# A change to a kernel

A Trainium2 kernel in raw Bass. Each change is traced through the code before it is run; then its result is given, and at the end why.

## The inputs

From the reference program:

~~~python
D_MODEL = 2048
BATCH = 1
SEQ = 1024
DEPTH = 1
DEC_BATCH = 8
DEC_SEQ = 4
PAST_LEN = 8192
PAGE_SIZE = 128
ML_H = 4
ML_W = D_MODEL // 2
ML_DH = ML_W // ML_H
SA_H = 4
SA_W = D_MODEL // 4
SA_DH = SA_W // SA_H
MEM_H = 4
MEM_W = D_MODEL // 4
MEM_DH = MEM_W // MEM_H
MIX_W = ML_W + SA_W + MEM_W
IDX_H = 8
IDX_D = 64
IDX_SCALE = (IDX_H * IDX_D) ** -0.5
TOPK_MAX = 256
N_MEM = 256
CHUNK = 64
Q_BLOCK = 128
ROPE_THETA = 10000.0
EPS = 1e-6
F32 = jnp.float32
IN_SPLITS = (
    ('ml_q', ML_W), ('ml_k', ML_W), ('ml_v', ML_W), ('ml_o', ML_W), ('ml_z', ML_W),
    ('ml_i', ML_H), ('ml_f', ML_H),
    ('sa_q', SA_W), ('sa_k', SA_W), ('sa_v', SA_W), ('sa_z', SA_W),
    ('idx_q', IDX_H * IDX_D), ('idx_k', IDX_D), ('idx_w', IDX_H),
    ('mem_q', MEM_W), ('mem_z', MEM_W),
)
IN_W = sum(w for _, w in IN_SPLITS)
kernel_name = 'hymba_mlstm_dsa_memory_decode_step'
_drawn_inputs = setup_inputs
def setup_inputs(seed: int = 0) -> dict:
    key = jax.random.key(seed)
    ks = jax.random.split(key, 24)
    n_pages = PAST_LEN // PAGE_SIZE
    n_used = DEC_BATCH * n_pages
    n_pool = n_used + (n_used + 3) // 4
    def nrm(k, shape, s=1.0):
        return s * jax.random.normal(k, shape, F32)
    page_table = jax.random.permutation(ks[10], n_pool)[:n_used].reshape(DEC_BATCH, n_pages).astype(jnp.int32)
    b_gates = jnp.concatenate([nrm(ks[14], (DEPTH, ML_H), 0.1), 3.0 + nrm(ks[15], (DEPTH, ML_H), 0.5)], axis=-1)
    return {
        'x_prompt': nrm(ks[0], (BATCH, SEQ, D_MODEL)),
        'x_sample': nrm(ks[1], (DEC_BATCH, DEC_SEQ, D_MODEL)),
        'state_mlstm_C': nrm(ks[2], (DEPTH, DEC_BATCH, ML_H, ML_DH, ML_DH), 0.05),
        'state_mlstm_n': nrm(ks[3], (DEPTH, DEC_BATCH, ML_H, ML_DH), 0.5),
        'state_mlstm_m': nrm(ks[4], (DEPTH, DEC_BATCH, ML_H)),
        'cache_k': nrm(ks[5], (DEPTH, n_pool, PAGE_SIZE, SA_H, SA_DH)),
        'cache_v': nrm(ks[6], (DEPTH, n_pool, PAGE_SIZE, SA_H, SA_DH)),
        'cache_kidx': nrm(ks[7], (DEPTH, n_pool, PAGE_SIZE, IDX_D)),
        'cache_mem_k': nrm(ks[8], (DEPTH, DEC_BATCH, N_MEM, MEM_H, MEM_DH)),
        'cache_mem_v': nrm(ks[9], (DEPTH, DEC_BATCH, N_MEM, MEM_H, MEM_DH)),
        'page_table': page_table,
        'mem_prompt': nrm(ks[11], (BATCH, N_MEM, D_MODEL)),
        'g_pre': 1.0 + nrm(ks[12], (DEPTH, D_MODEL), 0.05),
        'w_in': nrm(ks[13], (DEPTH, D_MODEL, IN_W), D_MODEL ** -0.5),
        'b_gates': b_gates,
        'g_head': 1.0 + nrm(ks[16], (DEPTH, ML_W), 0.05),
        'w_mem_k': nrm(ks[17], (DEPTH, D_MODEL, MEM_W), D_MODEL ** -0.5),
        'w_mem_v': nrm(ks[18], (DEPTH, D_MODEL, MEM_W), D_MODEL ** -0.5),
        'g_mem': 1.0 + nrm(ks[19], (DEPTH, D_MODEL), 0.05),
        'w_out': nrm(ks[20], (DEPTH, MIX_W, D_MODEL), MIX_W ** -0.5),
        'g_post': 1.0 + nrm(ks[21], (DEPTH, D_MODEL), 0.05),
    }
def setup_inputs(seed=0):
    import zlib
    import numpy as np
    out = dict(_drawn_inputs(seed))
    spreads = {}
    factors = {}
    for name, (base, spread) in spreads.items():
        noise = np.random.default_rng([zlib.crc32(name.encode()), seed]).standard_normal(out[name].shape)
        drawn = base * np.exp(spread * noise) if base else spread * noise
        out[name] = jnp.asarray(drawn.astype(out[name].dtype))
    for name, factor in factors.items():
        out[name] = (out[name] * factor).astype(out[name].dtype)
    return out
~~~

## The kernel

This version passes the check below. Parts that the changes do not touch are left out, as marked.

~~~python
import math
from contextlib import ExitStack
import numpy as np
import concourse.bass as bass
from concourse import mybir
F32 = mybir.dt.float32
I32 = mybir.dt.int32
U32 = mybir.dt.uint32
ALU = mybir.AluOpType
ACT = mybir.ActivationFunctionType
AX = mybir.AxisListType.X
P = 128
# ... lines 13 to 15 left out
DEC_B, DEC_T = 8, 4
NS = DEC_B * DEC_T
TOK = SEQ + NS
QT = SEQ // P
ML_H, ML_D = 4, 256
ML_W = ML_H * ML_D
CHUNK = P
NCH = SEQ // CHUNK
H, DH = 4, 128
# ... lines 25 to 28 left out
TOPK = 256
PAGE, N_PAGES, N_POOL = 128, 64, 640
PAST = PAGE * N_PAGES
# ... lines 32 to 36 left out
C_SK, C_SV, C_SZ, C_IQ = (C_SQ + HW * j for j in range(1, 5))
# ... lines 38 to 44 left out
T_Q, T_K, T_MQ, T_IQ, T_IK, T_SLOTS = 0, 4, 8, 12, 16, 17
NEG = -3.0e38
TAKEN = -3.3e38
class Order:
# ... lines 49 to 55 left out
    def then(self):
        self.eng.wait_ge(self.sem, self.total if self.i is None else self.i * self.per + self.total)
    def then_plain(self):
        self.then()
        self.eng.sem_inc(self.passed, 1)
    def step(self, ins):
        self(ins)
        self.then()
    def loop(self, n, per):
        with self.eng.Fori(0, n) as i:
            begin, self.i, self.per = self.total, i, per
            yield i
            assert self.total - begin == per, (self.total - begin, per)
            self.i = None
        self.total = begin + per * n
class Program:
    def __init__(self, nc, ins, outs):
        self.nc, self.ins, self.outs = nc, ins, outs
# ... lines 74 to 79 left out
    def queue_sems(self, name, n):
        return [self.outer.enter_context(self.nc.semaphore(f"{name}{j}")) for j in range(n)]
# ... lines 82 to 92 left out
    def sb(self, name, shape, dt=F32, at=None):
        return (at or self.outer).enter_context(self.nc.sbuf_tensor(name, shape, dt))
    def ps(self, name, shape, at, dt=F32):
        return at.enter_context(self.nc.psum_tensor(name, shape, dt))
    def scratch(self, name, shape, dt=F32):
        return self.nc.dram_tensor(name, shape, dt, kind="Internal").ap()
# ... lines 99 to 109 left out
def normalise(k):
    nc, ins = k.nc, k.ins
# ... lines 112 to 117 left out
    with ExitStack() as st:
# ... lines 119 to 123 left out
        ss = k.sb("ss", [P, 2], at=st)
# ... lines 125 to 130 left out
        def place(n, u, i, what):
# ... lines 132 to 138 left out
        def _(sp):
            sp.dma_start(k.ident[:], ins["ident"][:, :]).then_inc(gains, 16)
            sp.dma_start(gpre[:], ins["g_pre"][0:1, :].partition_broadcast(P)).then_inc(gains, 16)
            sp.dma_start(gmem[:], ins["g_mem"][0:1, :].partition_broadcast(P)).then_inc(gains, 16)
            for n, u, i, what in pairs(sp, QT, *rest):
                r = rows(what)
                src = {None: None, 0: ins["mem_prompt"][0:P, :], 1: ins["mem_prompt"][P:2 * P, :],
                       2: ins["x_sample"][:, :]}[what]
                if what is None:
                    src = ins["x_prompt"][bass.ds(n * P, P), :]
                sp.wait_ge(x_free, n + 1)
                sp.dma_start(xin[0:r, u, :], src).then_inc(k.x_loaded[u], 16)
        @block.scalar
        def _(act):
            for n, u, i, what in pairs(act, QT, *rest):
# ... lines 154 to 157 left out
                nc.scalar.activation(junk[0:r, :], xin[0:r, u, :], ACT.Square,
                                     accum_out=ss[0:r, u:u + 1]).then_inc(squares, 1)
# ... lines 160 to 174 left out
        def _(dve):
# ... lines 176 to 178 left out
            for n, u, i, what in pairs(dve, QT, *rest):
# ... lines 180 to 182 left out
                nc.vector.tensor_scalar(ms[0:r, u:u + 1], ss[0:r, u:u + 1], 1.0 / D, EPS, ALU.mult,
                                        ALU.add).then_inc(meaned, 1)
# ... lines 185 to 214 left out
class Projection:
    def __init__(self, k, tag, n_blocks, width, col0):
# ... lines 217 to 220 left out
        self.done = k.sem(f"bank_ready_{tag}")
# ... lines 222 to 225 left out
    def quarter(self, j):
        step = -(-self.w // 4)
# ... lines 228 to 252 left out
    def sync(self, sp, before_last=lambda: None):
# ... lines 254 to 265 left out
    def scalar(self, act, *segments):
# ... lines 267 to 269 left out
        first = 0
# ... lines 271 to 276 left out
    def evacuate(self, act, i, function):
        per = 2 * N_TILES
        for m in range(per):
            r = self.rows(m % N_TILES)[1]
            j = m % P_BANKS
            act.wait_ge(self.done, i * per + m + 1)
# ... lines 283 to 295 left out
    def tensor(self, pe):
        k = self.k
        per = 2 * N_TILES
        with pe.Fori(0, self.n // 2) as i:
            for u in range(2):
                pe.wait_ge(self.loaded[u], i * 32 + 32)
                for t in range(N_TILES):
# ... lines 303 to 316 left out
                    last.then_inc(self.done, 1)
                pe.wait_ge(self.done, i * per + N_TILES * (u + 1))
                pe.sem_inc(self.free, 1)
class Gates:
    def __init__(self, k, st):
        S = k.sem
        T = lambda name, shape: k.sb("gate_" + name, shape, F32, at=st)
        self.k = k
        self.loaded, self.steps, self.acted, self.ready, self.order, self.stored = (
            S("gates_loaded"), S("gate_steps"), S("gate_act"), S("gate_rows_ready"), S("gate_order"), S("gates_stored"))
        self.tables = [T(n, [ML_H, TOK]) for n in ("i", "f", "lf", "b", "m", "t", "rst", "isf")]
        self.small = [T("bias", [ML_H, 2])] + [T(n, [ML_H, 16]) for n in ("m0", "mp", "mn", "bl", "dk")]
    def load(self, sp):
        k, ins, g_in = self.k, self.k.ins, self.loaded
        gi, gf, _, _, _, _, rst, isf = self.tables
        bg, m0, *_ = self.small
        for c, dst in ((C_I, gi), (C_F, gf)):
            sp.dma_start(dst[:, :], k.proj[:, c:c + ML_H].rearrange("t h -> h t")).then_inc(g_in, 16)
        sp.dma_start(bg[:, :], ins["b_gates"][0:1, :].rearrange("o (g h) -> (o h) g", g=2)).then_inc(g_in, 16)
        sp.dma_start(m0[:, 0:DEC_B], ins["state_mlstm_m"].rearrange("b h -> h b")).then_inc(g_in, 16)
        sp.dma_start(rst[:, :], ins["not_first"][0:1, :].partition_broadcast(ML_H)).then_inc(g_in, 16)
        sp.dma_start(isf[:, :], ins["dec_first"][0:1, :].partition_broadcast(ML_H)).then_inc(g_in, 16)
# ... lines 339 to 362 left out
    def vector(self, dve):
        nc, g_abs, g_act, g_in, g_order = self.k.nc, self.steps, self.acted, self.loaded, self.ready
        order = Order(dve, self.order)
# ... lines 366 to 375 left out
        nc.vector.tensor_scalar(t1[:], t1[:], 1.0, None, ALU.add).then_inc(g_abs, 1)
# ... lines 377 to 388 left out
        for (x, cs, n), (y, _, _) in zip(chunks(mm), chunks(bb)):
# ... lines 390 to 400 left out
        for (x, cs, n), (y, _, _), (z, _, _), (w, _, _) in zip(chunks(lf), chunks(bb), chunks(gi), chunks(gf)):
# ... lines 402 to 409 left out
    nc, ins, outs = k.nc, k.ins, k.outs
# ... lines 411 to 465 left out
def rotate(k):
    nc, ins, outs = k.nc, k.ins, k.outs
# ... lines 468 to 476 left out
    with ExitStack() as st:
# ... lines 478 to 480 left out
        cs = k.sb("rot_cs", [P, 2, 2, DH // 2], at=st)
# ... lines 482 to 492 left out
        def _(sp):
            sp.dma_start(outs["prompt_v"][:, :], k.proj[0:SEQ, C_SV:C_SV + HW]).then_inc(vstored, 16)
            sp.dma_start(outs["sample_v"][:, :], k.proj[SEQ:TOK, C_SV:C_SV + HW]).then_inc(vstored, 16)
            for n, u, i, what in pairs(sp, QT, "sample"):
# ... lines 497 to 500 left out
                for dst, src in ((qk[0:r, u, :, :].rearrange("p h d -> p (h d)"), k.proj[rs, C_SQ:C_SV]),
# ... lines 502 to 505 left out
                    sp.dma_start(dst, src).then_inc(loaded[u], 16)
# ... lines 507 to 575 left out
        def _(act):
# ... lines 577 to 579 left out
            for n, u, i, what in pairs(act, QT, "sample"):
                r0, r = tile(n, what)
                cols = bass.ds(r0, r) if what is None else slice(r0, r0 + r)
# ... lines 583 to 590 left out
                rows = cols if what is None else slice(0, NS)
# ... lines 592 to 602 left out
S_COLS = PAST // 4 + DEC_T
MID = -3.15e38
def select(k):
    nc, ins = k.nc, k.ins
    pr = Projection(k, "b", B_BLOCKS, B_W, 0)
    S = k.sem
    const, wcol_in, small, iws_out = S("select_consts"), S("wcol_loaded"), S("select_small"), S("iws_stored")
    pages = k.queue_sems("pages_loaded", 2)
    pages_turned, kt_a, kt_v = S("pages_turned"), S("keysT_by_act"), S("keysT_by_dve")
    unit_turned, dotted, relu_s, summed = S("unit_turned"), S("unit_dotted"), S("unit_relu"), S("unit_summed")
    qz_ready, s_copied = S("qz_wz_ready"), S("decode_scores_copied")
    ki_in, q_in, q_free = S("kiT_loaded"), k.sems("qiT_loaded", 2), S("qiT_free")
# ... lines 615 to 622 stand in the diff
    k.pti_in, k.dots_s = S("pti_loaded"), S("key_dots_ready")
    UNITS = 32
    with ExitStack() as st:
        bank = [k.ps(f"sbank{j}", [P, 512], st) for j in range(8)]
# ... lines 627 to 633 left out
        relu = k.sb("relu", [P, 4, 512], at=st)
        late = k.sb("late", [P, 2112], at=st)
        iw = k.sb("iw", [P, 6, IDX_H], at=st)
        ktT = k.pout[:, 0:4, :].rearrange("p (u a) (b c) -> p u (a b) c", u=2, c=P)
# ... lines 638 to 648 stand in the diff
        ktn = k.sb("ktn", [P, NS], at=st)
        rn = k.sb("rn", [P, 16], at=st)
        pti = k.sb("pti", [P, 4], I32, at=st)
        ss = k.sb("decode_scores", [P, S_COLS], at=st)
        nbias = k.sb("nbias", [P, DEC_T], at=st)
# ... lines 654 to 673 stand in the diff
            for j in range(2):
                yield j, j, 2 + j, j % 2, 0, None
            with eng.Fori(0, 2) as i:
                for u in range(2):
# ... lines 678 to 680 left out
        def _(sp):
            sp.dma_start(pti[:], ins["page_table"].rearrange("(p b) j -> (b j) p", b=2)).then_inc(k.pti_in, 16)
            for s2 in range(2):
                rows = slice(64 * s2, 64 * s2 + 64)
                for par in range(2):
                    sp.dma_start(qi4[rows, par, :, :], k.headT[64 * par:64 * par + 64, T_IQ:T_IK, SEQ:TOK]
                                 ).then_inc(const, 16)
                sp.dma_start(kiT[rows, :], k.headT[0:IDX_D, T_IK, 0:SEQ]).then_inc(ki_in, 16)
            sp.dma_start(ktn[0:64, :], k.headT[0:IDX_D, T_IK, SEQ:TOK]).then_inc(const, 16)
            sp.dma_start(pick[:, :, :], ins["pick"].rearrange("p (s c) -> p s c", s=2)).then_inc(const, 16)
# ... lines 691 to 714 stand in the diff
            with sp.Fori(0, 2) as i:
                for u in range(2):
                    sp.wait_ge(q_free, i * 2 + u + 1)
                    sp.dma_start(qiT[:, u, :, :], k.headT[:, T_IQ:T_IK, bass.ds(i * 2 * P + (4 + u) * P, P)]
# ... lines 719 to 721 left out
        def _(pool):
            pool.wait_ge(k.pti_in, 16)
            for p in range(4):
                if p >= 2:
                    pool.wait_ge(pages_turned, p - 1)
# ... lines 727 to 734 stand in the diff
                nc.gpsimd.dma_start(k.cand[:, g, :], cidx[rows, :].bitcast(I32)).then_inc(cand_out, 16)
                nc.gpsimd.dma_start(v2[:, TOPK * g:TOPK * (g + 1)], vals[rows, :]).then_inc(vals_in, 16)
            pool.wait_ge(sel_ready, 12)
            tiles = [(0, 0), (1, 0), (2, 0), (3, 0)] + [(t, f) for t in range(4, QT) for f in range(2)]
# ... lines 739 to 759 stand in the diff
                for c in range(4):
                    pool.wait_ge(k_free, i * 4 + c + 1)
                    nc.gpsimd.tensor_copy(kidx[:, c:c + 1], k.rowid[:, bass.ds(i * 4 + c, 1)]).then_inc(kidx_set, 1)
                    if c % 2 == 0:
                        pool.wait_ge(qb_free, i * 2 + c // 2 + 1)
                        nc.gpsimd.dma_start(qb[:, c // 2, :], k.sq[bass.ds(i * 2 + c // 2, 1), :].partition_broadcast(P)
# ... lines 766 to 768 left out
                    nc.gpsimd.indirect_dma_start(
                        out=kg[:, c, :], out_offset=None, in_=ins["cache_k"][:, :],
                        in_offset=bass.IndirectOffsetOnAxis(ap=kidx[:, c:c + 1], axis=0)).then_inc(k_in[c], 16)
# ... lines 772 to 843 left out
        def _(act):
# ... lines 845 to 868 left out
            def silu_of_groups():
                act.wait_ge(accs, 84)
                zslot = [qiT[:, c, :, :].rearrange("p a b -> p (a b)") for c in range(2)]
                with act.Fori(0, QT) as i:
                    places = [k.proj[bass.ds(i * P, P), c:c + HW] for c in (C_SZ, C_MZ)]
# ... lines 874 to 889 left out
        def _(dve):
# ... lines 891 to 895 left out
            order.then()
            for b in range(DEC_B):
                for s2 in range(2):
                    rows = slice(64 * s2, 64 * s2 + 64)
# ... lines 900 to 909 left out
            order.then()
            dve.sem_inc(qz_ready, 1)
            for n in range(UNITS):
                dve.wait_ge(unit_turned, 2 * n + 2)
                if n >= 2:
                    dve.wait_ge(dotted, n - 1)
# ... lines 916 to 933 stand in the diff
                if i is None:
                    qr = qrel[:, 2 * tile + f:2 * tile + f + 1]
                    w = lambda h: iw[:, tile - 2, h:h + 1]
                else:
                    qr = qrel[:, bass.ds(tile * 2 + f, 1)]
                    w = lambda h: iw[:, bass.ds(tile - 2, 1), h:h + 1].rearrange("p a b -> p (a b)")
                nc.vector.tensor_scalar(dst, kpos[:], qr, NEG, ALU.is_gt, ALU.mult).then_inc(biased, 1)
                dve.wait_ge(biased, m + 1)
                for h in range(IDX_H):
# ... lines 943 to 945 left out
                    nc.vector.scalar_tensor_tensor(dst, relu[:, h % 4, :], w(h), dst, ALU.mult,
                                                   ALU.add).then_inc(accs, 1)
            dve.wait_ge(accs, 84)
            for t in range(2):
                nc.vector.tensor_scalar(causal[:, t, :], kpos[:], qrel[:, 2 * t:2 * t + 1], NEG, ALU.is_gt,
                                        ALU.mult).then_inc(sel_ready, 1)
            dve.wait_ge(s_copied, 5)
            for i in order.loop(TOPK // 8, 5):
                order(nc.vector.max(m8s[:], ss[:]))
                order.then_plain()
                order(nc.vector.max_index(c8s[:], m8s[:], ss[:]))
                order(nc.vector.tensor_copy(vals[:, bass.ds(i * 8, 8)], m8s[:]))
                order.then_plain()
# ... lines 959 to 965 stand in the diff
                for j, x in enumerate(spans):
                    order(nc.vector.max(m8[:, j, :], x))
                order.then_plain()
                for j, x in enumerate(spans):
                    order(nc.vector.match_replace(out=x, in_to_replace=m8[:, j, :], in_values=x, imm_value=TAKEN))
                order.then()
# ... lines 972 to 987 stand in the diff
            dve.sem_inc(gc_ready, 1)
            dve.sem_inc(k_free, 4)
            dve.sem_inc(qb_free, 2)
            dve.sem_inc(k.dots_s, 2)
            with dve.Fori(0, 16) as i:
                for c in range(4):
# ... lines 994 to 1000 left out
                    nc.vector.tensor_reduce(
                        k.sck[:, c % 2, bass.ds(i * 8 + 4 * q, 4)],
                        prod[:, c % 2, :].rearrange("p (h d) -> p h d", h=H), AX, ALU.add).then_inc(k.dots_s, 1)
# ... lines 1004 to 1006 left out
class Attention:
# ... lines 1008 to 1011 left out
    def load(self, sp, t, u):
        k, s = self.k, self.s
        rows = bass.ds(t * P + self.t0 * P, P)
# ... lines 1015 to 1019 left out
    def store(self, sp, t, u):
        k, s = self.k, self.s
        sp.wait_ge(s.finished, t * H + (self.tb * H + H))
        sp.dma_start(k.hcat[bass.ds(t * P + self.t0 * P, P), self.co:self.co + HW],
# ... lines 1024 to 1038 left out
        base = self.tb * H
# ... lines 1040 to 1076 left out
    def scalar(self, act):
        k, s, nc, w = self.k, self.s, self.k.nc, self.width
        base = self.tb * H
        with act.Fori(0, self.tiles // 2) as i:
            def weigh(j):
# ... lines 1082 to 1084 left out
                src = k.lg[:, j % 2, 0:w] if self.biased else k.bank[2 * (j % 2)][:, 0:w]
# ... lines 1086 to 1100 left out
        base = self.tb * H
# ... lines 1102 to 1158 left out
def attend(k):
    nc, ins, outs = k.nc, k.ins, k.outs
    S = k.sem
# ... lines 1162 to 1176 left out
    mvd_in, v_in = S("dec_memv_loaded"), k.queue_sems("v_gathered", 32)
# ... lines 1178 to 1181 left out
    with ExitStack() as st:
# ... lines 1183 to 1191 left out
        VR = 32
# ... lines 1193 to 1206 left out
        runs = [Attention(k, s, 0, 4, 512, T_Q, True, C_SZ, ML_W, 0),
# ... lines 1208 to 1212 left out
        def _(sp):
            for t in range(DEC_T):
                for dst, src in ((k.kn4, outs["sample_k"]), (k.vn4, outs["sample_v"])):
                    sp.dma_start(dst[t, :, :, :], src.rearrange("(b t) c -> b t c", t=DEC_T)[:, t:t + 1, :]
                                 .to_broadcast([DEC_B, DEC_T, HW])).then_inc(new_stored, 16)
# ... lines 1218 to 1225 left out
            for dst, src in ((kn, k.kn4), (vn, k.vn4)):
                for t in range(DEC_T):
                    sp.dma_start(dst[:, t, :], src[t].rearrange("b t (h d) -> (b t h) d", h=H)).then_inc(small_in, 16)
# ... lines 1229 to 1253 left out
        def _(pool):
            for c in range(N_B):
# ... lines 1256 to 1259 left out
                nc.gpsimd.indirect_dma_start(
                    out=vg[:, c % VR, :], out_offset=None, in_=ins["cache_v"][:, :],
                    in_offset=bass.IndirectOffsetOnAxis(ap=k.rowid[:, c:c + 1], axis=0)).then_inc(v_in[c % VR], 16)
        @block.tensor
        def _(pe):
# ... lines 1265 to 1310 left out
            pe.wait_ge(mkd_kept, 2 + DEC_B * H)
# ... lines 1312 to 1316 left out
            pe.wait_ge(mvd_in, 16 * DEC_B)
# ... lines 1318 to 1364 left out
        def _(dve):
# ... lines 1366 to 1385 left out
            nbias = nprod[:, 0, 0:DEC_T]
# ... lines 1387 to 1390 left out
            nc.vector.tensor_reduce(stat[:, 0:1], lt[:], AX, ALU.max, negate=True).then_inc(pd_max, 1)
# ... lines 1392 to 1396 left out
            for i in order.loop(DEC_B // 2, 2 * H):
                for n in range(2 * H):
# ... lines 1399 to 1401 left out
                    nc.vector.tensor_copy(
                        pz[:, n % 2, :].rearrange("p (b t h) -> p b t h", t=DEC_T, h=H)[:, bass.ds(i * 2 + u, 1), :, h],
                        mqT[:, h, bass.ds(i * 8 + 4 * u, DEC_T)].unsqueeze(1)).then_inc(qz_ready, 1)
            dve.wait_ge(mdots, 3 + DEC_B * H)
# ... lines 1406 to 1450 left out
O_W = 512
O_B = D // O_W
# ... lines 1453 to 1455 left out
def project_bc(k):
    nc, ins = k.nc, k.ins
    S = k.sem
    w_in, h_in, y_out = k.sems("w_bc_loaded", O_B), k.sems("bc_loaded", 2), k.sems("y_part_stored", O_B)
    k.w_a_in = k.queue_sems("w_a_loaded", O_B)
    turned, kept_a, kept_v, done, copied = (
        S("bc_turned"), S("bcT_by_act"), S("bcT_by_dve"), S("bc_bank_ready"), S("bc_bank_copied"))
    HT = KT // 2
    with ExitStack() as st:
# ... lines 1465 to 1473 left out
        def _(sp):
# ... lines 1475 to 1477 left out
            def weights(dst, first, b, sem):
                cs = slice(b * O_W, (b + 1) * O_W)
# ... lines 1480 to 1503 left out
        def keep(eng, half, t, sem):
            r = rows(t)[1]
            eng.wait_ge(turned, t + 1)
            if t >= 2:
                eng.wait_ge(done, (t - 1) * O_B)
            dst, src = hT[:, t % 2, 4 * half:4 * half + 4, 0:r], turn[2 * (t % 2) + half][:, :, 0:r]
            if half == 0:
                nc.scalar.activation(dst, src, ACT.Copy).then_inc(sem, 1)
            else:
                nc.vector.tensor_copy(dst, src).then_inc(sem, 1)
        @block.scalar
        def _(act):
            keep(act, 0, 0, kept_a)
            for t in range(QT + 1):
                for b in range(O_B if t < QT else 1):
                    act.wait_ge(done, t * O_B + b + 1)
# ... lines 1520 to 1529 left out
        def _(pe):
# ... lines 1531 to 1541 left out
            for t in range(QT):
                pe.wait_ge(kept_a, t + 1)
                pe.wait_ge(kept_v, t + 1)
                for b in range(O_B):
# ... lines 1546 to 1551 left out
                    last.then_inc(done, 1)
# ... lines 1553 to 1561 left out
            last.then_inc(done, 1)
def mix_out(k):
    nc, ins, outs = k.nc, k.ins, k.outs
    S = k.sem
# ... lines 1566 to 1597 left out
    with ExitStack() as st:
        T = lambda name, shape: k.sb("mo_" + name, shape, F32, at=st)
# ... lines 1600 to 1607 left out
        ss, ms = T("out_squares", [P, 2, O_B]), T("out_stats", [P, 2, 2])
# ... lines 1609 to 1616 left out
        small, hjunk, nrow = T("small", [P, 2, 4]), T("hjunk", [P, ML_D]), T("nrow", [2 * ML_H, P])
        r12 = y[0:3 * ML_H, 1, 0:TOK]
        ds, rowd = T("dec_states", [P, 4, 2, V1]), T("dec_rows_everywhere", [P, 2, ML_H, NS])
# ... lines 1620 to 1636 left out
        def _(sp):
            def load(n):
                c, h, r = n // ML_H, n % ML_H, n % 4
                at = slice(c * P, (c + 1) * P)
                for dst, c0 in ((q, C_Q), (kk, C_K), (o, C_O), (z, C_Z)):
                    sp.dma_start(dst[:, r, :], k.proj[at, c0 + h * ML_D:c0 + (h + 1) * ML_D]).then_inc(loaded[r], 16)
# ... lines 1643 to 1654 left out
            sp.dma_start(rowd[:, :, :, :], k.grows[0:2, :, SEQ:TOK].rearrange("(o a) h t -> o a h t", o=1)
                         .partition_broadcast(P)).then_inc(consts_in, 16)
            sp.dma_start(dkb[:, :, :].rearrange("p h c -> p (h c)"),
                         k.gdecay[:, :].rearrange("(o h) c -> o (h c)", o=1).partition_broadcast(P)).then_inc(consts_in, 16)
            sp.dma_start(cmask[:, :], ins["causal"][:, :]).then_inc(consts_in, 16)
            sp.dma_start(gain[:, :], ins["g_head"][0:1, :].partition_broadcast(P)).then_inc(consts_in, 16)
# ... lines 1661 to 1665 left out
            for j in range(4):
                sp.dma_start(ds[:, j, :, 0:ML_D], state_of(ins["state_mlstm_C"], 0, j)).then_inc(d_state_in[j], 16)
# ... lines 1668 to 1670 left out
            sp.dma_start(g[:], ins["g_post"][0:1, :].partition_broadcast(P)).then_inc(g_in, 16)
            for s in slots:
                if s == 0:
                    for h in range(ML_H):
# ... lines 1675 to 1678 left out
                        sp.dma_start(dgain[at, :], ins["g_head"][0:1, hd].partition_broadcast(NS)).then_inc(dg_in, 16)
                        sp.dma_start(demn[at, :], k.grows[3, h:h + 1, SEQ:TOK].rearrange("o t -> t o")).then_inc(dg_in, 16)
                        cs = slice(O_W * h, O_W * (h + 1))
                        sp.dma_start(gq[at, :], ins["g_post"][0:1, cs].partition_broadcast(NS)).then_inc(g_in, 16)
                        sp.dma_start(same_row[at, :].rearrange("p (j q) -> p j q", j=O_B),
                                     ins["ident"][0:NS, 0:NS].unsqueeze(1).to_broadcast([NS, O_B, NS])).then_inc(g_in, 16)
# ... lines 1685 to 1734 left out
            for j in range(4):
                sp.wait_ge(d_stored[j], 16 * DEC_B)
            sp.wait_ge(dec_out, 16 * O_B)
        @block.vector
        def _(dve):
# ... lines 1740 to 1772 left out
            def update(n):
# ... lines 1774 to 1777 left out
                for x in range(2):
                    nc.vector.scalar_tensor_tensor(state[:, h, x, :], state[:, h, x, :], dkb[:, h, c:c + 1],
                                                   kv[x][:, 0:V1], ALU.mult, ALU.add).then_inc(c_done, 1)
# ... lines 1781 to 1783 left out
            def scale(n):
                c, b = n // O_B, n % O_B
                cs = slice(b * O_W, (b + 1) * O_W)
                dve.wait_ge(out_done, n + 1)
                dve.wait_ge(y_in[c % 2], 16 * (c // 2 + 1))
                nc.vector.tensor_tensor(y[:, c % 2, cs], y[:, c % 2, cs], acc[n % 2][:, :], ALU.add).then_inc(scaled, 1)
# ... lines 1790 to 1794 left out
            def final(c):
# ... lines 1796 to 1798 left out
                nc.vector.scalar_tensor_tensor(y[:, c % 2, :], y[:, c % 2, :], ms[:, c % 2, 1:2], xin[:, :], ALU.mult,
                                               ALU.add).then_inc(y_ready, 1)
            def slot_for(m):
# ... lines 1802 to 1809 left out
                nc.vector.tensor_copy(ds[:, h, :, ML_D:V1], nT[:, :, m:m + 1]).then_inc(d_col, 1)
            def bring_forward(m):
# ... lines 1812 to 1815 left out
                for x in range(2):
                    nc.vector.scalar_tensor_tensor(ds[:, h, x, :], ds[:, h, x, :], dkb[:, h, 8 + b:9 + b],
                                                   kv[x][:, 0:V1], ALU.mult, ALU.add).then_inc(d_c, 1)
                dve.wait_ge(d_c, 2 * m + 2)
                nc.vector.tensor_copy(nnT[:, :, m:m + 1], ds[:, h, :, ML_D:V1]).then_inc(d_n, 1)
# ... lines 1821 to 1900 left out
            nc.vector.tensor_tensor(dy[:, :], dy[:, :], acc0[:, :], ALU.add).then_inc(scaled, 1)
# ... lines 1902 to 1905 left out
            nc.vector.tensor_scalar(ms[:, 0, 0:1], acc1[:, 0:1], 1.0 / D, EPS, ALU.mult, ALU.add).then_inc(meaned, 1)
# ... lines 1907 to 1911 left out
        def _(act):
# ... lines 1913 to 1925 left out
            def square(n):
                act.wait_ge(rd_ready, n + 1)
                nc.scalar.activation(hjunk[:, :], num_at[:, 0:ML_D], ACT.Square, scale=small[:, n % 2, 0:1],
                                     accum_out=small[:, n % 2, 1:2]).then_inc(sq_ready, 1)
            def out_square(n):
# ... lines 1931 to 1936 left out
                nc.scalar.activation(junk[:, :], y[:, c % 2, b * O_W:(b + 1) * O_W], ACT.Square,
                                     accum_out=ss[:, c % 2, b:b + 1]).then_inc(squared, 1)
# ... lines 1939 to 1980 left out
            nc.scalar.activation(junk[:, :], dy[:, :], ACT.Square, accum_out=ss[:, 0, 0:1]).then_inc(squared, 1)
        @block.gpsimd
        def _(pool):
            def log_decay(n):
# ... lines 1985 to 1988 left out
                nc.gpsimd.tensor_tensor(ee[:, n % 2, :], rows[:, n % 4, 0, :], cmask[:], ALU.add).then_inc(e_ready, 1)
# ... lines 1990 to 2001 left out
            def root(n):
# ... lines 2003 to 2007 left out
                nc.gpsimd.tensor_tensor(small[:, u, 3:4], small[:, u, 2:3], k.mhalf[:, :], ALU.pow).then_inc(rooted, 1)
            def gain_of(n):
                c, cs = n // O_B, slice(n % O_B * O_W, (n % O_B + 1) * O_W)
# ... lines 2011 to 2013 left out
                nc.gpsimd.tensor_tensor(y[:, c % 2, cs], y[:, c % 2, cs], g[:, cs], ALU.mult).then_inc(gained, 1)
# ... lines 2015 to 2019 left out
            for s in slots:
# ... lines 2021 to 2040 left out
                if m is not None:
# ... lines 2042 to 2046 left out
                    nc.gpsimd.tensor_tensor(dk1[:, m % 2, :], dkw[:, h * ML_D:(h + 1) * ML_D],
                                            drow[:, b:b + 1].to_broadcast([NS, ML_D]), ALU.mult).then_inc(k_slot, 1)
# ... lines 2049 to 2064 left out
        def _(pe):
# ... lines 2066 to 2223 left out
            nc.tensor.matmul(acc1[:, 0:1], same_row[:, :], ss[:, 0, 0:1], start=True, stop=True).then_inc(totalled, 1)
def build(nc, ins, outs):
    k = Program(nc, ins, outs)
    with k.outer, nc.allow_non_contiguous_dma("small tables change layout on their way"):
        k.w_in_v = ins["w_in"].rearrange("(c p) n -> p c n", p=P)
        k.proj = k.scratch("proj", [TOK, IN_W])
        k.headT = k.scratch("headT", [P, T_SLOTS, TOK])
        k.ident = k.sb("ident_sb", [P, P])
# ... lines 2232 to 2241 stand in the diff
        k.odec = k.scratch("decode_attention", [2, NS, HW])
        k.hcat = k.scratch("hcat", [TOK, D])
        k.grows = k.scratch("gate_rows", [5, ML_H, TOK])
        k.gdecay = k.scratch("gate_decay", [ML_H, 16])
        k.rids = k.sb("rids", [P, 2 * NS], I32)
        k.rowid = k.sb("rowid", [P, 2 * NS], I32)
        k.rbias = k.sb("rbias", [P, 2 * NS])
# ... lines 2249 to 2258 left out
        k.y_part = k.scratch("y_of_groups_b_c", [SEQ, D])
        k.y_part_dec = k.scratch("y_of_groups_b_c_decode", [P, O_W])
# ... lines 2261 to 2263 left out
def tables():
    pos = np.concatenate([np.arange(SEQ), np.tile(PAST + np.arange(DEC_T), DEC_B)]).astype(np.float32)
# ... lines 2266 to 2269 left out
    row = np.arange(P)
    g, b, t = row // NS, row % NS // DEC_T, row % DEC_T
    new = np.arange(DEC_T)
    new_bias = np.where((g[:, None] == 0) & (new[None] <= t[:, None]), 0.0, NEG)
# ... lines 2274 to 2279 left out
    return {
# ... lines 2281 to 2284 left out
        "dec_row_of": (np.arange(NS)[:, None] // DEC_T == np.arange(DEC_B)[None]).astype(np.float32),
        "rot128": rot(DH // 2), "rot64": rot(IDX_D // 2), "ident": np.eye(P, dtype=np.float32),
        "kpos": np.arange(512, dtype=np.float32)[None],
        "qrel": (row[:, None] + np.array([[i * P - 512 * f for i in range(QT) for f in range(2)]])).astype(np.float32),
        "new_bias": new_bias.astype(np.float32), "pick": pick.reshape(P, 16).astype(np.float32),
        "slot0": (2 * 32 * (g // 2) + g % 2).astype(np.float32)[:, None],
        "slot_step": (2 * np.arange(32, dtype=np.float32))[None],
        "new_ids": np.repeat((N_POOL * PAGE + np.arange(DEC_B)[None] * DEC_T + new[:, None])[:, :, None],
                             2 * DEC_T, 2).reshape(1, -1).astype(np.float32),
        "head_pick": (row[:, None] % H == np.arange(H)[None]).astype(np.float32),
        "new_rid": (N_POOL * PAGE + b[:, None] * DEC_T + new[None]).astype(np.int32),
        "row_base": (row * S_COLS).astype(np.float32)[:, None],
        "cand_base": (np.arange(NS) * 4 * TOPK).astype(np.float32)[:, None],
# ... lines 2298 to 2325 left out
    ins = {n: nc.dram_tensor(f"in_{n}", a.shape, mybir.dt.from_np(a.dtype), kind="ExternalInput").ap()
           for n, a in arrays.items()}
# ... lines 2328 to 2331 left out
~~~

## The check

Each version is built for the chip and then run in the instruction-level simulator with its race detector on. The run must end, and the outputs must be finite and agree with the reference within bounds. A version can fail by a data race, a semaphore race, a deadlock, NaN or inf, wrong values, a read of memory that it has not written, or a refusal by the build. The simulator fills memory that was never written with NaN and refuses most reads of bytes that still belong to an earlier tile.

## Change 1, to the kernel above

~~~diff
--- before.py
+++ after.py
@@ -615,8 +615,9 @@
     dots, relus, accs, biased = S("dots_ready"), S("relu_ready"), S("score_summed"), S("score_biased")
     order_sem, dve_passed, pool_passed = S("select_dve_order"), S("dve_wait_passed"), S("pool_wait_passed")
     sel_ready, (sel_out,) = S("selection_ready"), k.queue_sems("selection_stored", 1)
-    rid_ready, cand_ready, adr_ready, gc_ready = S("rid_ready"), S("cand_ready"), S("adr_ready"), S("rid_clamped")
-    rid_out, cand_out, vals_in, adr_out, adr_in, g1_done, g2_done = k.queue_sems("selected_dma", 7)
+    cand_ready, starts_ready, list_ready, gc_ready = (
+        S("cand_ready"), S("list_starts_ready"), S("merged_list_ready"), S("rid_clamped"))
+    cand_out, vals_in, lists_in, list_out, list_in = k.queue_sems("selected_dma", 5)
     k_in, k_free, qb_in = k.queue_sems("k_gathered", 4), S("k_free"), k.queue_sems("qb_loaded", 2)
     z_in, z_done, z_out = k.sems("z_loaded", 2), S("z_silu"), k.sems("z_stored", 2)
     qb_free, kidx_set = S("qb_free"), S("kidx_set")
@@ -638,11 +639,8 @@
         qi4 = k.sb("qi4", [P, 2, 4, NS], at=st)
         qz = late[:, 0:DEC_B * P].rearrange("p (b c) -> p b c", c=P)
         wz = late[:, DEC_B * P:2 * DEC_B * P].rearrange("p (b c) -> p b c", c=P)
-        rid = late[:, 0:S_COLS].bitcast(I32)
-        newrid = k.sb("newrid", [P, DEC_T], I32, at=st)
         m8s = k.sb("m8s", [P, 8], at=st)
         c8s = k.sb("c8s", [P, 8], U32, at=st)
-        c2s = k.sb("c2s", [NS, 8], U32, at=st)
         kidx = k.sb("kidx", [P, 4], I32, at=st)
         pick = k.sb("pick_sb", [P, 2, 8], at=st)
         wcol = k.sb("wcol", [P, 4], at=st)
@@ -654,20 +652,23 @@
         kpos = k.sb("kpos_sb", [P, 512], at=st)
         qrel = k.sb("qrel_sb", [P, 2 * QT], at=st)
         slot0 = k.sb("slot0_sb", [P, 1], at=st)
-        sstep = k.sb("sstep", [P, 32], at=st)
-        rbase = k.sb("rbase", [P, 1], at=st)
+        code = k.sb("slot_code", [P, 1], at=st)
         cbase = k.sb("cbase", [NS, 1], at=st)
-        ptr = k.sb("ptr", [P, N_PAGES], I32, at=st)
-        ptf = k.sb("ptf", [P, N_PAGES], at=st)
+        ptb = k.sb("pages_everywhere", [P, DEC_B, N_PAGES], I32, at=st)
+        new0 = k.sb("first_new_rid", [P, 2 * NS], at=st)
         vals = k.sb("vals", [P, TOPK], at=st)
         cidx = k.sb("cidx", [P, TOPK], U32, at=st)
         m8 = k.sb("m8", [P, 6, 8], at=st)
         v2 = relu[0:NS, 2:4, :].rearrange("p a b -> p (a b)")
         causal = relu[:, 0:2, :]
-        p2 = k.sb("p2", [NS, TOPK], U32, at=st)
+        lists = late[0:NS, 0:4 * TOPK].bitcast(I32).rearrange("t (g n) -> t g n", g=4)
+        merged, shift = (late[0:NS, x * TOPK:(x + 1) * TOPK].bitcast(I32) for x in (4, 5))
+        taken, first, start = (k.sb(x, [NS, 4], d, at=st) for x, d in (("taken", F32), ("first", F32), ("start", I32)))
         m2 = k.sb("m2", [NS, 8], at=st)
         i1 = k.sb("i1", [P, 64], I32, at=st)
-        i2 = k.sb("i2", [P, 64], I32, at=st)
+        place, slot, page = (k.sb(x, [P, 64], I32, at=st) for x in ("place", "slot", "page"))
+        is_new = k.sb("is_new", [P, 64], at=st)
+        hit = ss[:, 0:32 * N_PAGES].rearrange("p (c j) -> p c j", j=N_PAGES)
         kg, qb, prod = sc[:, 0:4, :], sc[:, 4:6, :], sc[:, 6:8, :]
         block = st.enter_context(nc.Block())
         def items(eng):
@@ -691,24 +692,20 @@
             for b in range(DEC_B):
                 sp.dma_start(k.iws[b, :, :].rearrange("h t -> t h"),
                              k.proj[SEQ + DEC_T * b:SEQ + DEC_T * (b + 1), C_IW:C_MQ]).then_inc(iws_out, 16)
-            sp.dma_start(k.pt4[:, :, :], ins["page_table"].unsqueeze(1).to_broadcast([DEC_B, DEC_T, N_PAGES])
-                         ).then_inc(iws_out, 16)
-            sp.wait_ge(iws_out, 16 * (DEC_B + 1))
+            sp.wait_ge(iws_out, 16 * DEC_B)
             for b2 in range(2):
                 for s2 in range(2):
                     r = 64 * b2 + 32 * s2
                     sp.dma_start(wcol[r:r + 32, :], k.iws.rearrange("(p b) h t -> b (h t) p", b=2)[b2]
                                  ).then_inc(const, 16)
-            for name, dst in (("new_bias", nbias), ("qrel", qrel), ("slot0", slot0), ("row_base", rbase),
-                              ("cand_base", cbase)):
+            for name, dst in (("new_bias", nbias), ("qrel", qrel), ("slot0", slot0), ("cand_base", cbase)):
                 sp.dma_start(dst[:], ins[name][:, :]).then_inc(small, 16)
-            for name, dst in (("kpos", kpos), ("slot_step", sstep)):
-                sp.dma_start(dst[:], ins[name][0:1, :].partition_broadcast(P)).then_inc(small, 16)
-            sp.dma_start(newrid[:], ins["new_rid"][:, :]).then_inc(small, 16)
+            sp.dma_start(kpos[:], ins["kpos"][0:1, :].partition_broadcast(P)).then_inc(small, 16)
+            sp.dma_start(new0[:], ins["new_ids"][0:1, 0:2 * NS].partition_broadcast(P)).then_inc(small, 16)
+            sp.dma_start(ptb[:, :, :].rearrange("p b j -> p (b j)"),
+                         ins["page_table"].rearrange("(o b) j -> o (b j)", o=1).partition_broadcast(P)).then_inc(small, 16)
             sp.dma_start(iw[:, :, :], k.proj[2 * P:SEQ, C_IW:C_MQ].rearrange("(i p) h -> p i h", p=P)
                          ).then_inc(small, 16)
-            for g in range(4):
-                sp.dma_start(ptr[32 * g:32 * g + 32, :], k.pt4.rearrange("b t j -> (b t) j")).then_inc(small, 16)
             n = 0
             for tile, u in ((2, 0), (3, 1)):
                 sp.dma_start(qiT[:, u, :, :], k.headT[:, T_IQ:T_IK, tile * P:(tile + 1) * P]).then_inc(q_in[u], 16)
@@ -727,8 +724,6 @@
                 nc.gpsimd.indirect_dma_start(
                     out=ki[p % 2], out_offset=None, in_=ins["cache_kidx"][:, :],
                     in_offset=bass.IndirectOffsetOnAxis(ap=pti[:, p:p + 1], axis=0)).then_inc(pages[p % 2], 16)
-            pool.wait_ge(rid_ready, 2)
-            nc.gpsimd.dma_start(k.rid_d[:, :], rid).then_inc(rid_out, 16)
             pool.wait_ge(cand_ready, 1)
             for g in range(4):
                 rows = slice(NS * g, NS * g + NS)
@@ -739,21 +734,18 @@
             for m, (t, f) in enumerate(tiles):
                 src = causal[:, m, :] if m < 2 else sc[:, m - 2, :]
                 nc.gpsimd.dma_start(k.sel[t * P:(t + 1) * P, 512 * f:512 * f + 512], src).then_inc(sel_out, 16)
-            pool.wait_ge(adr_ready, 1)
-            nc.gpsimd.dma_start(k.adr.rearrange("(t c) -> t c", c=TOPK), p2[:].bitcast(I32)).then_inc(adr_out, 16)
-            pool.wait_ge(adr_out, 16)
+            pool.wait_ge(starts_ready, 4)
+            pool.wait_ge(cand_out, 64)
+            runs = bass.AP(k.cand.tensor, k.cand.offset, [[1, (4 * NS - 1) * TOPK + 1], [1, TOPK]])
+            for g in range(4):
+                nc.gpsimd.indirect_dma_start(
+                    out=lists[:, g, :], out_offset=None, in_=runs,
+                    in_offset=bass.IndirectOffsetOnAxis(ap=start[:, g:g + 1], axis=0)).then_inc(lists_in, 16)
+            pool.wait_ge(list_ready, 7)
+            nc.gpsimd.dma_start(k.adr.rearrange("(t c) -> t c", c=TOPK), merged).then_inc(list_out, 16)
+            pool.wait_ge(list_out, 16)
             with nc.allow_non_contiguous_dma("indices, one to a partition"):
-                nc.gpsimd.dma_start(i1[:], k.adr.rearrange("(c p) -> p c", p=P)).then_inc(adr_in, 16)
-            pool.wait_ge(adr_in, 16)
-            pool.wait_ge(cand_out, 64)
-            pool.wait_ge(rid_out, 16)
-            for src, dst, table, done in ((i1, i2, k.cand.rearrange("t g (c o) -> (t g c) o", o=1), g1_done),
-                                          (i2, k.rids, k.rid_d.rearrange("p (c o) -> (p c) o", o=1), g2_done)):
-                for c in range(2 * NS):
-                    nc.gpsimd.indirect_dma_start(
-                        out=dst[:, c:c + 1], out_offset=None, in_=table,
-                        in_offset=bass.IndirectOffsetOnAxis(ap=src[:, c:c + 1], axis=0)).then_inc(done, 16)
-                pool.wait_ge(done, 16 * 2 * NS)
+                nc.gpsimd.dma_start(i1[:], k.adr.rearrange("(c p) -> p c", p=P)).then_inc(list_in, 16)
             pool.wait_ge(gc_ready, 1)
             pool.wait_ge(sel_out, 16 * 12)
             with pool.Fori(0, 16) as i:
@@ -916,18 +908,12 @@
                 nc.vector.tensor_copy(ktT[:, n % 2, 4:8, :].rearrange("p a b -> p (a b)"),
                                       bank[5][:, :]).then_inc(kt_v, 1)
             dve.wait_ge(summed, UNITS + 1)
-            dve.wait_ge(small, 16 * 13)
+            dve.wait_ge(small, 16 * 8)
             for j in range(4):
                 nc.vector.tensor_copy(ss[:, 512 * j:512 * (j + 1)], bank[j][:, :]).then_inc(s_copied, 1)
             nc.vector.tensor_tensor(ss[:, S_COLS - DEC_T:], bank[7][:, 0:4], nbias[:], ALU.add).then_inc(s_copied, 1)
             order(nc.vector.tensor_scalar(iw[:], iw[:], IDX_SCALE, None, ALU.mult))
-            order(nc.vector.tensor_scalar(ptf[:], ptr[:], float(PAGE), slot0[:], ALU.mult, ALU.add))
-            order.then()
-            nc.vector.tensor_tensor(rid[:, 0:PAST // 4].rearrange("p (s j) -> p s j", j=N_PAGES),
-                                    ptf[:].unsqueeze(1).to_broadcast([P, 32, N_PAGES]),
-                                    sstep[:].unsqueeze(2).to_broadcast([P, 32, N_PAGES]),
-                                    ALU.add).then_inc(rid_ready, 1)
-            nc.vector.tensor_copy(rid[:, S_COLS - DEC_T:], newrid[:]).then_inc(rid_ready, 1)
+            order(nc.vector.tensor_scalar(code[:], slot0[:], 4096.0, None, ALU.mult))
             dve.sem_inc(accs, 4)
             for m, mm, tile, u, f, i in items(dve):
                 dst = sc[:, mm, :] if i is None else sc[:, bass.ds(m, 1), :].rearrange("p a b -> p (a b)")
@@ -959,7 +945,7 @@
                 order(nc.vector.match_replace(out=ss[:], in_to_replace=m8s[:], in_values=ss[:], imm_value=TAKEN))
                 order(nc.vector.tensor_copy(cidx[:, bass.ds(i * 8, 8)], c8s[:]))
                 order.then()
-            nc.vector.tensor_scalar(cidx[:].bitcast(I32), cidx[:], rbase[:], None, ALU.add).then_inc(cand_ready, 1)
+            nc.vector.tensor_scalar(cidx[:].bitcast(I32), cidx[:], code[:], None, ALU.add).then_inc(cand_ready, 1)
             spans = [sc[:, 0, :], sc[:, 1, :]] + [
                 sc[:, 2 * j:2 * j + 2, :].rearrange("p a b -> p (a b)") for j in range(1, 5)]
             for i in order.loop(TOPK // 8, 12):
@@ -972,16 +958,50 @@
             for m in range(10):
                 nc.vector.tensor_scalar(sc[:, m, :], sc[:, m, :], MID, NEG, ALU.is_ge, ALU.mult).then_inc(sel_ready, 1)
             dve.wait_ge(vals_in, 64)
-            for i in order.loop(TOPK // 8, 4):
+            for i in order.loop(TOPK // 8, 2):
                 order(nc.vector.max(m2[:], v2))
                 order.then_plain()
-                order(nc.vector.max_index(c2s[:], m2[:], v2))
-                order.then_plain()
                 order(nc.vector.match_replace(out=v2, in_to_replace=m2[:], in_values=v2, imm_value=TAKEN))
-                order(nc.vector.tensor_copy(p2[:, bass.ds(i * 8, 8)], c2s[:]))
                 order.then()
-            nc.vector.tensor_scalar(p2[:].bitcast(I32), p2[:], cbase[:], None, ALU.add).then_inc(adr_ready, 1)
-            dve.wait_ge(g2_done, 16 * 64)
+            order.step(nc.vector.tensor_scalar(v2, v2, MID, None, ALU.is_lt))
+            order(nc.vector.memset(first[:, 0:1], 0.0))
+            order.step(nc.vector.tensor_reduce(taken[:], v2.rearrange("t (g n) -> t g n", g=4), AX, ALU.add))
+            for g in range(3):
+                order.step(nc.vector.tensor_tensor(first[:, g + 1:g + 2], first[:, g:g + 1], taken[:, g:g + 1], ALU.add))
+            order.step(nc.vector.tensor_scalar(taken[:], first[:], cbase[:], -1.0, ALU.subtract, ALU.mult))
+            for g in range(4):
+                nc.vector.tensor_scalar(start[:, g:g + 1], taken[:, g:g + 1], float(TOPK * g), None, ALU.add
+                                        ).then_inc(starts_ready, 1)
+            dve.wait_ge(lists_in, 64)
+            nc.vector.tensor_copy(merged, lists[:, 0, :]).then_inc(list_ready, 1)
+            for g in range(1, 4):
+                dve.wait_ge(list_ready, 2 * g - 1)
+                order.step(nc.vector.tensor_tensor(shift, lists[:, g, :], merged, ALU.subtract))
+                nc.vector.scalar_tensor_tensor(shift, kpos[0:NS, 0:TOPK], first[:, g:g + 1], shift, ALU.is_ge,
+                                               ALU.mult).then_inc(list_ready, 1)
+                dve.wait_ge(list_ready, 2 * g)
+                nc.vector.tensor_tensor(merged, merged, shift, ALU.add).then_inc(list_ready, 1)
+            dve.wait_ge(list_in, 16)
+            order(nc.vector.tensor_scalar(place[:], i1[:], 4095, None, ALU.bitwise_and))
+            order(nc.vector.tensor_scalar(slot[:], i1[:], 12, None, ALU.logical_shift_right))
+            order.then()
+            order(nc.vector.tensor_scalar(page[:], place[:], N_PAGES - 1, None, ALU.bitwise_and))
+            order(nc.vector.tensor_scalar(is_new[:], place[:], float(PAST // 4), None, ALU.is_ge))
+            order.step(nc.vector.tensor_scalar(i1[:], place[:], 6, None, ALU.logical_shift_right))
+            order(nc.vector.scalar_tensor_tensor(slot[:], i1[:], 2.0, slot[:], ALU.mult, ALU.add))
+            order(nc.vector.scalar_tensor_tensor(place[:], place[:], float(PAST // 4), new0[:], ALU.subtract, ALU.add))
+            for x in range(2):
+                cs = slice(32 * x, 32 * x + 32)
+                order.step(nc.vector.tensor_tensor(hit, kpos[:, 0:N_PAGES].unsqueeze(1).to_broadcast([P, 32, N_PAGES]),
+                                                   page[:, cs].unsqueeze(2).to_broadcast([P, 32, N_PAGES]), ALU.is_equal))
+                order.step(nc.vector.tensor_tensor(
+                    hit.rearrange("p (b c) j -> p b c j", c=8), hit.rearrange("p (b c) j -> p b c j", c=8),
+                    ptb[:, 4 * x:4 * x + 4, :].unsqueeze(2).to_broadcast([P, 4, 8, N_PAGES]), ALU.mult))
+                order.step(nc.vector.tensor_reduce(k.rbias[:, cs], hit, AX, ALU.add))
+            order.step(nc.vector.scalar_tensor_tensor(slot[:], k.rbias[:], float(PAGE), slot[:], ALU.mult, ALU.add))
+            order.step(nc.vector.tensor_tensor(place[:], place[:], slot[:], ALU.subtract))
+            order.step(nc.vector.tensor_tensor(place[:], place[:], is_new[:], ALU.mult))
+            order.step(nc.vector.tensor_tensor(k.rids[:], slot[:], place[:], ALU.add))
             order(nc.vector.tensor_scalar(k.rbias[:], k.rids[:], float(N_POOL * PAGE), NEG, ALU.is_ge, ALU.mult))
             order(nc.vector.tensor_scalar(k.rowid[:], k.rids[:], float(N_POOL * PAGE - 1), None, ALU.min))
             order.then()
@@ -2232,10 +2252,8 @@
         k.mhalf = k.sb("mhalf", [P, 1])
         k.sq = k.scratch("roped_q_of_decode", [NS, HW])
         k.iws = k.scratch("decode_index_weights", [DEC_B, IDX_H, DEC_T])
-        k.pt4 = k.scratch("pages_of_token", [DEC_B, DEC_T, N_PAGES], I32)
         k.cand = k.scratch("candidates", [NS, 4, TOPK], I32)
-        k.rid_d = k.scratch("row_ids", [P, S_COLS], I32)
-        k.adr = k.scratch("selected_candidates", [NS * TOPK], I32)
+        k.adr = k.scratch("merged_lists", [NS * TOPK], I32)
         k.sel = k.scratch("selection_bias", [SEQ, SEQ])
         k.kn4 = k.scratch("new_keys_of_rows", [DEC_T, DEC_B, DEC_T, HW])
         k.vn4 = k.scratch("new_values_of_rows", [DEC_T, DEC_B, DEC_T, HW])
~~~

### Trace

1. Hunks in order.
   - Semaphores: `rid_ready`, `adr_ready` and five DMA semaphores go. `starts_ready`, `list_ready`, `lists_in`, `list_out`, `list_in` come.
   - Buffers: `rid`, `newrid`, `c2s`, `sstep`, `rbase`, `ptr`, `ptf`, `p2`, `i2` go. `code`, `ptb`, `new0`, `taken`, `first`, `start`, `place`, `slot`, `page`, `is_new` come. `lists`, `merged`, `shift` are views of `late`, and `hit` is a view of `ss`.
   - sync: fewer constant loads; `iws_out` is waited at 128.
   - gpsimd: 128 one-element gathers become four run gathers.
   - vector: `small` is waited at 128; the row-id table and one `order.then()` go; candidates carry a slot code; the merge and the decode of ids are new.
   - build: `pt4` and `rid_d` go, and `adr` is renamed.

2. Counts of the loads. `iws_out` receives eight DMAs, so 16*8 is met. `small` receives new_bias, qrel, slot0, cand_base, kpos, new0, ptb and iw, which are eight, so 128 is the full sum. `new_ids` has 4*8*8 = 256 entries; the slice 0:64 is new=0, eight equal entries per sequence b.

3. Code range. `slot0` is 0, 1, 64 or 65. The largest code is 65*4096 + 2051 = 268291, below 2^24, so fp32 arithmetic on int32 is exact. The place is at most 2051, below 4096, so the fields do not overlap. `code` is written through `order` before the loop whose `order.then()` counts it, and `cidx + code` comes after that loop.

4. The removed `order.then()`. It used to cover both `ptf` and the scaling of `iw` in place. Does anything still stand between the `iw` scaling and `w(h)` in `scalar_tensor_tensor`? The order is: iw op, code op, a `tensor_scalar` with `.then_inc(biased, 1)`, then `dve.wait_ge(biased, m + 1)`, then the first read of `iw`. The wait needs the completion of a VectorE instruction issued after the iw op. The Trainium skill's PSUM page calls VectorE's queue strict FIFO, and the Vector page says one intervening DVE op removes the measured stale read. Here a full completion wait on a later op stands between. The kernel itself uses one increment on the `last` matmul of a PE group in the same spirit, though on another engine. What remains open is whether the detector credits a later VectorE completion to the earlier op; lines 943 to 945 are not shown. This is a residual risk, not a shown race.

5. Selection loop, now `per` 2. It has one ordered `max` and one ordered `match_replace`, so the assertion holds. After 32 trips 256 values in `v2` are TAKEN (-3.3e38), below MID (-3.15e38), while NEG stays above it. `is_lt` therefore marks exactly the chosen ones. Each list is sorted descending, so the chosen ones form a prefix, ties included.

6. Starts. `first[g]` is the sum of `taken` of earlier lists. `taken` becomes (first - cbase)*-1 = cbase - first, then 256g is added. For t=0, g=1 with first=256 the start is 0. For t=31, g=3, first=0 it is 31*1024 + 768 = 32512, and `runs` has 127*256 + 1 = 32513 rows. The last run ends at 32767, the last element of `cand`. No index is out of range. The chain runs through `order.step`; the memset of `first[:, 0:1]` is counted by the next step.

7. The overlapping source. `runs` has row step 1 and row length 256, with index on axis 0. If the index multiplies the access pattern's step of 1, the row is `cand[start : start+256]`. If the builder took the row length instead, the result would be wrong. The Trainium skill does not say, so the printed pattern is read as written. A DMA source may repeat elements by the DMA page.

8. Gather ordering. gpsimd waits `starts_ready` 4 and `cand_out` 64, both full totals. VectorE waits `lists_in` 64, the full total of four DMAs, so no intermediate value is trusted.

9. Does `late` still hold live data when `lists` lands? Columns 0:1536 overlap `qz` and `wz`. VectorE waits `summed` at UNITS+1 long before; the old `rid` was written over the same columns after that same wait. All 32 rows of `lists` are filled before reading, and `merged` and `shift` are written first. Other users of `late` in left-out lines cannot be seen.

10. Merge. The copy gives list_ready 1. g=1 waits 1, shift makes 2, waits 2, add makes 3. g=2 runs 3, 4, 5. g=3 runs 5, 6, 7. gpsimd waits 7. Position n takes list g when n >= first[g], and `lists[t,g,n]` is `cand[t,g,n-first[g]]`. For n below first the element is from list g-1 of the same token, finite and multiplied by zero. Reuse of `shift` is behind `list_ready` 3 and 5.

11. Return path. `list_out` 16 stands before the read of `adr`; VectorE waits `list_in` 16 before reading `i1`. Column c holds token c//2, so b = c//8, which agrees with `new0` and with `ptb[:, 4x:4x+4]` spread over eight columns.

12. Decode. page = place & 63, slot = code>>12 plus 2*(place>>6), row = page id*128 + slot: the old ptf + sstep formula. For place 2048 to 2051 the id is new0 + place - 2048, the old `newrid`. Is `place` overwritten too soon? `page` and `is_new` read it, and `order.step` on `i1` waits for both before `place` is rewritten. The next step covers `slot` and `place`. Largest id 81951 is exact.

13. `hit` is 32*64 = 2048 columns of `ss`, which has 2052; its last reader is the VectorE selection loop. Page id through `is_equal`, `mult` and an F32 `tensor_reduce` is exact. `rbias` is consumed before its final rewrite by the stepped ops.

14. Deadlock and space. VectorE needs `vals_in` (after `cand_ready`), then gpsimd needs `sel_ready` 12, already given, then starts, lists, merged, ids, `gc_ready`: no cycle. Growth is about 1.4 KB per partition; the total cannot be formed.

15. Weighing. The merged order within 256 keys differs from the old one, but the printed bias follows each id. The riskiest accesses are `runs`, read by its own step of 1 and bounded at 32512, and `iw`, closed by `dve.wait_ge(biased, m + 1)`. No failure follows from the printed lines, so a pass is the forecast.

Verdict before the run: it passes the check (chance of passing: 70 in 100).

### Result

The version was refused by the build.

~~~text
AssertionError: indirect_dma_start: the indexed AP [[1, 32513], [1, 256]] (in_ when in_offset is given, out when out_offset is given) must be contiguous. The chip reads each indexed row at base + index * (product of the sizes after the offset axis) and ignores the AP's strides. Index a contiguous view instead, for example flatten the tensor and multiply the indices by the real row stride.
  line 2275, in build: k.run(select)
  line 85, in run: stage(self)
  line 718, in select: @block.gpsimd
  line 741, in _: nc.gpsimd.indirect_dma_start(
~~~

## Trying a fix

The message names the gather source `runs`, built as `[[1, 32513], [1, 256]]`: (4 * 32 - 1) * 256 + 1 = 32513 rows, each 256 long but only one element apart. The builder requires a contiguous indexed pattern, because the chip ignores its strides and multiplies the index by the sizes after the offset axis, here 256. The change supplied `start` as an element offset up to 32512, so the step of 1 that trace step 7 relied on would not apply. A repair must make the multiplier 1 without changing `start`. The flat one-column view of `k.cand`, which the old element gathers used, does that; each `lists[:, g, :]` row still asks for 256 elements. Scaling `start` cannot help, since its values are not all multiples of 256. The other printed gathers index whole rows of their tables.

~~~diff
--- before.py
+++ after.py
@@ -737,5 +737,5 @@
             pool.wait_ge(starts_ready, 4)
             pool.wait_ge(cand_out, 64)
-            runs = bass.AP(k.cand.tensor, k.cand.offset, [[1, (4 * NS - 1) * TOPK + 1], [1, TOPK]])
+            runs = k.cand.rearrange("t g (c o) -> (t g c) o", o=1)
             for g in range(4):
                 nc.gpsimd.indirect_dma_start(
~~~

The view is contiguous, with 32768 rows of one element, so the index multiplier becomes 1 and the last run, 32512 to 32767, stays inside `cand`. No count or space total changes. The main risk is that the builder or simulator takes the transfer length from the one-column source instead of the 256-column destination; the advice to flatten speaks against that. Later lines of the merge and decode may still hide a fault, and so may the removed wait for `iw`. Chance of passing: 66 in 100.

The patched version passed the check.

The run confirms that the one-column view builds, that the 256-column destination sets the length of each run, and that the merge and decode agree with the reference; the patched version was not run on a chip. The patch cures the fault: the factor on `start` is really 1. It gives up no part of the change and adds no wait. The removed wait for `iw`, named as a risk in the forecast, led to no failure in this run.

## Why change 1 failed

The rule that decides the case is in the message: strides do not scale the index, only the sizes after the offset axis do. Before the change, the gathers from `k.cand` went through a contiguous view of one-element rows, where step and row size were both 1, so an element number served as the index. Under the refused pattern even a modest start would miss: a start of 129 would address element 129*256 = 33024, beyond the 32768 elements of `cand`.

On a chip. The build refuses this version, so no program exists and nothing reaches a chip.

The trace in hindsight. Step 7 went wrong. It saw the question, "If the builder took the row length instead, the result would be wrong", then closed it with "the printed pattern is read as written". The DMA page's allowance for a source that repeats concerns elements named twice, not how an index is scaled.

The printed code held a warning. The other indirect gathers whose source is shown index plain views, such as `ins["cache_k"][:, :]`, or the removed `k.cand.rearrange("t g (c o) -> (t g c) o", o=1)`, where row step and row size agree. `runs` made them differ.

Step 6's "No index is out of range" and step 15's "bounded at 32512" rested on the same assumption, though their arithmetic is right for a factor of 1. The code that step 4 called a residual risk stays in the patched version, which drops the same `order.then()` and passed.

To carry over. When a change hands an indirect gather a hand-built access pattern, compare the step of the indexed axis with the product of the sizes after it: the index is scaled by that product, and a pattern where the two differ is refused as not contiguous. The axes after the indexed one must be packed as well, since the whole pattern has to be contiguous.
